# Layout of the stored values in DRAM, fewer value loads per scan step, and the order of prefetch DMAs on the sync queue

A Trainium2 kernel in raw Bass, reviewed for correctness before it was run.

## The reference

~~~python
import math
import jax, jax.numpy as jnp
from jax import lax
import numpy as np
D_MODEL = 1024
BATCH = 1
SEQ = 1024
DEPTH = 1
HEAD_DIM = 64
RWKV_DIM = D_MODEL // 2
RWKV_HEADS = RWKV_DIM // HEAD_DIM
ATT_DIM = D_MODEL - RWKV_DIM
ATT_HEADS = ATT_DIM // HEAD_DIM
KV_HEADS = 2
KV_DIM = KV_HEADS * HEAD_DIM
MIX_DIM = RWKV_DIM + ATT_DIM
DECAY_LORA = 64
ICLR_LORA = 64
GATE_LORA = 128
SHIFT_DIM = 3 * RWKV_DIM + DECAY_LORA + ICLR_LORA + GATE_LORA
PROJ_DIM = SHIFT_DIM + ATT_DIM + 2 * KV_DIM
WINDOW = 128
BLOCK = 128
D_FF = 2816
CONV_WIDTH = 3
NORM_EPS = 1e-6
LNX_EPS = 64e-5
L2_EPS = 1e-12
MASK_VALUE = -1e30
kernel_name = "hymba_rwkv7_swa_alibi_convffn_encoder"
def rms_norm(x, g):
    xf = x.astype(jnp.float32)
    y = xf * lax.rsqrt(jnp.mean(xf * xf, axis=-1, keepdims=True) + NORM_EPS)
    return (y * g.astype(jnp.float32)).astype(x.dtype)
def split_cols(p, sizes):
    offsets = [int(o) for o in np.cumsum(sizes)[:-1]]
    return jnp.split(p, offsets, axis=-1)
def token_shift(p, mu_prev, mu_next):
    zero = jnp.zeros_like(p[:, :1])
    prev = jnp.concatenate([zero, p[:, :-1]], axis=1)
    nxt = jnp.concatenate([p[:, 1:], zero], axis=1)
    return p + (prev - p) * mu_prev + (nxt - p) * mu_next
def alibi_slopes(n_heads):
    return jnp.asarray(2.0 ** (-8.0 * np.arange(1, n_heads + 1, dtype=np.float32) / n_heads), jnp.float32)
def rwkv7_bidirectional(r, k, v, wd, ad, gd, decay_w0, decay_w2, iclr_a0, iclr_a2,
                        gate_g2, k_k, k_a, r_k, lnx_g, lnx_b):
    B, T, C = r.shape
    H, N = RWKV_HEADS, HEAD_DIM
    f32 = jnp.float32
    w_log = -jax.nn.softplus(-(decay_w0[:, None, None, :]
                               + jnp.einsum('btr,zrc->zbtc', jnp.tanh(wd), decay_w2))) - 0.5
    decay = jnp.exp(-jnp.exp(w_log.astype(f32))).reshape(2, B, T, H, N)
    a = jax.nn.sigmoid(iclr_a0 + ad @ iclr_a2)
    kk = (k * k_k).reshape(B, T, H, N).astype(f32)
    kk = kk / jnp.maximum(jnp.sqrt(jnp.sum(kk * kk, axis=-1, keepdims=True)), L2_EPS)
    k = k * (1.0 + (a - 1.0) * k_a)
    rh, kh, vh, ah = (t.reshape(B, T, H, N) for t in (r, k, v, a))
    def both_dirs(t):
        t = t.astype(f32)
        return jnp.stack([t, t[:, ::-1]], axis=0).transpose(2, 0, 1, 3, 4)
    dec = jnp.stack([decay[0], decay[1][:, ::-1]], axis=0).transpose(2, 0, 1, 3, 4)
    xs = (both_dirs(rh), dec, both_dirs(kh), both_dirs(vh),
          both_dirs(-kk), both_dirs(kk * ah.astype(f32)))
    def step(S, inp):
        rt, wt, kt, vt, at, bt = inp
        Sa = jnp.einsum('zbhij,zbhj->zbhi', S, at)
        S = S * wt[..., None, :] + Sa[..., :, None] * bt[..., None, :] + vt[..., :, None] * kt[..., None, :]
        return S, jnp.einsum('zbhij,zbhj->zbhi', S, rt)
    S0 = jnp.zeros((2, B, H, N, N), f32)
    _, ys = lax.scan(step, S0, xs)
    y = (ys[:, 0] + ys[::-1, 1]).transpose(1, 0, 2, 3)
    mu = jnp.mean(y, axis=-1, keepdims=True)
    var = jnp.mean(jnp.square(y - mu), axis=-1, keepdims=True)
    y = ((y - mu) * lax.rsqrt(var + LNX_EPS)).reshape(B, T, C)
    y = (y * lnx_g.astype(f32) + lnx_b.astype(f32)).astype(r.dtype)
    bonus = jnp.sum(rh * kh * r_k, axis=-1, keepdims=True) * vh
    g = jax.nn.sigmoid(gd) @ gate_g2
    return (y + bonus.reshape(B, T, C)) * g
def windowed_gqa_alibi(q, k, v, sink):
    B, T, H, D = q.shape
    Hkv = k.shape[2]
    G = H // Hkv
    nb = T // BLOCK
    f32 = jnp.float32
    qb = q.reshape(B, nb, BLOCK, Hkv, G, D)
    def band(t):
        tp = jnp.pad(t, ((0, 0), (WINDOW, WINDOW), (0, 0), (0, 0)))
        return jnp.concatenate([tp[:, o:o + T].reshape(B, nb, BLOCK, Hkv, D)
                                for o in (0, BLOCK, 2 * BLOCK)], axis=2)
    kb, vb = band(k), band(v)
    s = jnp.einsum('bnqhgd,bnkhd->bnhgqk', qb, kb).astype(f32) * (D ** -0.5)
    q_off = jnp.arange(BLOCK)
    k_off = jnp.arange(3 * BLOCK) - BLOCK
    dist = jnp.abs(k_off[None, :] - q_off[:, None])
    key_pos = jnp.arange(nb)[:, None] * BLOCK + k_off[None, :]
    valid = (dist <= WINDOW)[None] & ((key_pos >= 0) & (key_pos < T))[:, None, :]
    slopes = alibi_slopes(H).reshape(Hkv, G)
    s = s - slopes[:, :, None, None] * dist.astype(f32)
    s = jnp.where(valid[None, :, None, None], s, MASK_VALUE)
    sink_col = jnp.broadcast_to(sink.astype(f32).reshape(Hkv, G)[:, :, None, None], s.shape[:-1] + (1,))
    p = jax.nn.softmax(jnp.concatenate([s, sink_col], axis=-1), axis=-1)[..., :-1]
    o = jnp.einsum('bnhgqk,bnkhd->bnqhgd', p.astype(v.dtype), vb)
    return o.reshape(B, T, H * D)
def depthwise_conv_centred(h, w, b):
    C = h.shape[-1]
    y = lax.conv_general_dilated(h, w[:, None, :].astype(h.dtype), window_strides=(1,),
                                 padding=((CONV_WIDTH // 2, CONV_WIDTH // 2),),
                                 dimension_numbers=('NWC', 'WIO', 'NWC'),
                                 feature_group_count=C)
    return y + b
def setup_inputs(seed: int = 0) -> dict:
    key = jax.random.key(seed)
    ks = jax.random.split(key, 24)
    L, D, F = DEPTH, D_MODEL, D_FF
    nrm = lambda k, shape, s: jax.random.normal(k, shape, jnp.float32) * s
    return {
        "x": nrm(ks[0], (BATCH, SEQ, D), 1.0),
        "ln1_g": 1.0 + nrm(ks[1], (L, D), 0.02),
        "w_in": nrm(ks[2], (L, D, PROJ_DIM), D ** -0.5),
        "shift_mu_prev": jax.random.uniform(ks[3], (L, SHIFT_DIM), jnp.float32, 0.0, 0.5),
        "shift_mu_next": jax.random.uniform(ks[4], (L, SHIFT_DIM), jnp.float32, 0.0, 0.5),
        "decay_w0": jax.random.uniform(ks[5], (L, 2, RWKV_DIM), jnp.float32, -6.0, -1.0),
        "decay_w2": nrm(ks[6], (L, 2, DECAY_LORA, RWKV_DIM), 0.5 * DECAY_LORA ** -0.5),
        "iclr_a0": nrm(ks[7], (L, RWKV_DIM), 0.1),
        "iclr_a2": nrm(ks[8], (L, ICLR_LORA, RWKV_DIM), 0.5 * ICLR_LORA ** -0.5),
        "gate_g2": nrm(ks[9], (L, GATE_LORA, RWKV_DIM), GATE_LORA ** -0.5),
        "k_k": 0.85 + nrm(ks[10], (L, RWKV_DIM), 0.05),
        "k_a": 1.0 + nrm(ks[11], (L, RWKV_DIM), 0.05),
        "r_k": nrm(ks[12], (L, RWKV_HEADS, HEAD_DIM), 0.1),
        "lnx_g": 1.0 + nrm(ks[13], (L, RWKV_DIM), 0.02),
        "lnx_b": nrm(ks[14], (L, RWKV_DIM), 0.02),
        "attn_sink": nrm(ks[15], (L, ATT_HEADS), 1.0),
        "w_out": nrm(ks[16], (L, MIX_DIM, D), MIX_DIM ** -0.5),
        "ln2_g": 1.0 + nrm(ks[17], (L, D), 0.02),
        "ffn_w_gate": nrm(ks[18], (L, D, F), D ** -0.5),
        "ffn_w_up": nrm(ks[19], (L, D, F), D ** -0.5),
        "ffn_conv_w": nrm(ks[20], (L, CONV_WIDTH, F), CONV_WIDTH ** -0.5),
        "ffn_conv_b": nrm(ks[21], (L, F), 0.02),
        "ffn_w_down": nrm(ks[22], (L, F, D), F ** -0.5),
        "lnf_g": 1.0 + nrm(ks[23], (D,), 0.02),
    }
def reference(x, ln1_g, w_in, shift_mu_prev, shift_mu_next, decay_w0, decay_w2, iclr_a0,
              iclr_a2, gate_g2, k_k, k_a, r_k, lnx_g, lnx_b, attn_sink, w_out, ln2_g,
              ffn_w_gate, ffn_w_up, ffn_conv_w, ffn_conv_b, ffn_w_down, lnf_g):
    B, T, _ = x.shape
    for l in range(DEPTH):
        h = rms_norm(x, ln1_g[l])
        p = h @ w_in[l]
        p_rwkv = token_shift(p[..., :SHIFT_DIM], shift_mu_prev[l], shift_mu_next[l])
        r, k, v, wd, ad, gd = split_cols(p_rwkv, [RWKV_DIM, RWKV_DIM, RWKV_DIM,
                                                  DECAY_LORA, ICLR_LORA, GATE_LORA])
        q, ka, va = split_cols(p[..., SHIFT_DIM:], [ATT_DIM, KV_DIM, KV_DIM])
        o_rwkv = rwkv7_bidirectional(r, k, v, wd, ad, gd, decay_w0[l], decay_w2[l],
                                     iclr_a0[l], iclr_a2[l], gate_g2[l], k_k[l], k_a[l],
                                     r_k[l], lnx_g[l], lnx_b[l])
        o_att = windowed_gqa_alibi(q.reshape(B, T, ATT_HEADS, HEAD_DIM),
                                   ka.reshape(B, T, KV_HEADS, HEAD_DIM),
                                   va.reshape(B, T, KV_HEADS, HEAD_DIM), attn_sink[l])
        x = x + jnp.concatenate([o_rwkv, o_att], axis=-1) @ w_out[l]
        h = rms_norm(x, ln2_g[l])
        gate = depthwise_conv_centred(h @ ffn_w_gate[l], ffn_conv_w[l], ffn_conv_b[l])
        x = x + (jax.nn.gelu(gate, approximate=False) * (h @ ffn_w_up[l])) @ ffn_w_down[l]
    return rms_norm(x, lnf_g)
_drawn_inputs = setup_inputs
def setup_inputs(seed=0):
    import zlib
    import numpy as np
    out = dict(_drawn_inputs(seed))
    spreads = {}
    factors = {'ln1_g': 3.418,
     'decay_w2': 6.188,
     'iclr_a0': 3.711,
     'lnx_g': 20.733,
     'lnx_b': 22.071,
     'attn_sink': 42.792,
     'ln2_g': 3.813,
     'ffn_conv_b': 5.299,
     'lnf_g': 8.435}
    for name, (base, spread) in spreads.items():
        noise = np.random.default_rng([zlib.crc32(name.encode()), seed]).standard_normal(out[name].shape)
        drawn = base * np.exp(spread * noise) if base else spread * noise
        out[name] = __import__('jax').numpy.asarray(drawn.astype(out[name].dtype))
    for name, factor in factors.items():
        out[name] = (out[name] * factor).astype(out[name].dtype)
    return out
~~~

## The kernel before

This version passed the check below.

Parts that the change does not touch are left out, as marked.

~~~python
import math
from contextlib import ExitStack
import numpy as np
import concourse.bass as bass
from concourse import mybir
F32 = mybir.dt.float32
F32R = mybir.dt.float32r
ALU = mybir.AluOpType
ACT = mybir.ActivationFunctionType
AX = mybir.AxisListType
P = 128
T = 1024
D = 1024
HD = 64
KD = D // P
RW = 512
NPAIR = RW // P
NT = T // P
C = 32
NC = T // C
CP = C + 1
TP = NC * CP
F = 2816
KF = F // P
AH = 8
GH = 4
BAND = 3 * P
DECAY = math.exp(-0.5)
KRV = (1, 0, 2)
NORM_EPS = 1e-6
LNX_EPS = 64e-5
L2_EPS = 1e-12
FREE = 1
GROUPS = ((0, 8), (8, 8), (16, 6))
GK = 8
HALF = 512
COLS = {}
# ... lines 38 to 43 left out
NPAR = _n
def hymba_block(nc, a):
    with ExitStack() as ctx:
        def sb(name, shape):
            return ctx.enter_context(nc.sbuf_tensor(name, shape, F32))
        def sem(name):
            return ctx.enter_context(nc.semaphore(name))
        def dram(name, shape):
            return nc.dram_tensor(name, shape, F32, kind="Internal").ap()
# ... lines 53 to 72 left out
        PC = sb("PC", [P, 2, NPAIR, NC])
        xT = sb("xT", [P, KD, T])
        WPART = KD * P
        H_AT = 2 * GK * T + 6 * WPART
        SG_AT = H_AT + 2 * KD * T
        WORK = SG_AT - KD * T
# ... lines 79 to 89 left out
        RAW_AT = 2 * GK * T + 4 * WPART - KD * T
# ... lines 91 to 107 left out
        banks = ctx.enter_context(nc.psum_tensor("banks", [P, 8, HALF], F32))
# ... lines 109 to 120 left out
        L = [w(TP) for _ in range(2)]
        E_AT = w.at
        E = [w(TP) for _ in range(2)]
        Ei = [w(TP) for _ in range(2)]
        reset = w(2, TP)
        AR, BK = w(NC, 2, C), w(NC, 2, C)
# ... lines 127 to 130 left out
        M, TI = ([xflat[:, (2 * i + z) * 2 * C * C:(2 * i + z + 1) * 2 * C * C].rearrange("p (e a b) -> p e a b", e=2, a=C)
# ... lines 132 to 142 left out
        UV = [w(2, 2, NPAIR, HD) for _ in range(2)]
        S = w(2, NPAIR, HD)
# ... lines 145 to 150 left out
        PT = w(3, 2, 2, P)
# ... lines 152 to 196 left out
        NCONST = 8
        start_at_one = [s[n] for n in """p_mm ic_mm bkt_ready G_ready pt_out o_out gram_mm v_stored BK_stored
            AR_stored G_stored pt_mm o_mm bkt_mm p_exp s_exp y_normed""".split()]
        start_at_one += ys_stored + added + gu_done + wt["lo"] + wt["used"] + g_split + [sz[z][n] for z in range(2) for n in ("Y_out", "S_add")]
# ... lines 201 to 203 left out
        LAST_UNIT = first_unit(GROUPS[-1][0]) + GROUPS[-1][1] + KD // 2 - 1
        def chunked(x, z, excl):
            v = x.rearrange("p (c t) -> p c t", t=CP)
            first = (0 if excl else 1) if z == 0 else (1 if excl else 0)
            return v[:, :, first:first + C]
        @block.sync
        def _(sp):
# ... lines 211 to 224 left out
            def load_gram(j, z):
                sp.wait_ge(s["G_stored"], 32 * j + 16 * (z + 1) + FREE)
                for e in range(2):
                    src = G_d[z][bass.ds(j, 1), 64 * e:64 * e + C].rearrange("o s (c x) -> (o c) s x", x=2 * C)[:, :, 0:C]
                    sp.dma_start(M[z][C * j:C * (j + 1), e, :, :], src).then_inc(M_loaded[z], 16)
            for j in range(NPAIR):
                pair = bass.ds(j, 1)
                sp.wait_ge(s["ic_mm"], j + FREE)
                sp.dma_start(lw, a["lora_w"][pair].rearrange("o p n -> (o p) n")).then_inc(s["lw_full"], 16)
                for i in range(3):
                    sp.wait_ge(s["p_mm"], 3 * j + 3 + i + FREE)
                    sp.dma_start(W3[i], a["w_in"][bass.ds(3 * j + (5 + i), 1)].rearrange("o p k n -> (o p) k n"))\
                      .then_inc(w_full[i], 16)
                for z in range(2):
                    sp.wait_ge(s["ab_ready"], 2 * j + z + 1)
                    sp.dma_start(AR_d[z][pair].rearrange("o p n -> (o p) n"), AR.rearrange("p c a t -> p (c a t)"))\
                      .then_inc(s["AR_stored"], 16)
                    if z == 1:
                        load_gram(j, 0)
                    sp.wait_ge(s["G_ready"], 2 * j + z + 1 + FREE)
                    sp.dma_start(G_d[z][pair].rearrange("o p n -> (o p) n"), G.rearrange("p c t -> p (c t)"))\
                      .then_inc(s["G_stored"], 16)
                    sp.wait_ge(s["bkt_ready"], 2 * j + z + 1 + FREE)
                    for odd in range(2):
                        for e in range(2):
                            dst = BK_d[z][pair, 64 * e:64 * e + 64].rearrange("o p (c q n) -> (o p) c q n", q=2, n=HD)
                            sp.dma_start(dst[:, :, odd, :], BKt[64 * odd:64 * odd + 64, :, HD * e:HD * e + HD])\
                              .then_inc(s["BK_stored"], 16)
                    if z == 0:
                        sp.wait_ge(s["vts_ready"], j + 1)
                        sp.dma_start(v_d.rearrange("(b p) n -> p b n", p=P)[:, :, bass.ds(j * P, P)], vts)\
                          .then_inc(s["v_stored"], 16)
                load_gram(j, 1)
            for i in range(3, 6):
                sp.wait_ge(s["qkv_mm"], i - 2)
                sp.dma_start(W3[i % 3], a["w_in"][14 + i]).then_inc(w_full[i % 3], 16)
            sp.wait_ge(s["qkv_mm"], 6)
            sp.wait_ge(s["BK_stored"], 16 * 8 * NPAIR + FREE)
            sp.wait_ge(s["AR_stored"], 16 * 2 * NPAIR + FREE)
            sp.wait_ge(s["v_stored"], 16 * NPAIR + FREE)
            v_rows = v_d.rearrange("(c t) (j e i) -> c e t j i", t=C, j=NPAIR, e=2)
            def load_scan(i, slot, given=True, inverses=True):
                for z in range(2):
                    c = (4 * i + 2 * slot) if z == 0 else (i * -4 + (NC - 2 - 2 * slot))
                    for dst, src, n in ((ARs, AR_d, 2 * C), (Gs, G_d, 2 * C), (BKs, BK_d, HD)) if given else ():
                        sp.dma_start(dst[slot][:, z], src[z].rearrange("j p n -> p j n")[:, :, bass.ds(c * n, 2 * n)])\
                          .then_inc(scan_full[slot], 16)
                    for e in range(2):
                        if inverses:
                            sp.dma_start(TIs[slot][64 * e:64 * e + C, z],
                                         TI_d[z, :, e].rearrange("j s n -> s j n")[:, :, bass.ds(c * C, 2 * C)])\
                              .then_inc(scan_full[slot], 16)
                        for cc in range(2) if given else ():
                            sp.dma_start(UV[slot][64 * e + C:64 * e + 2 * C, z, cc],
                                         v_rows[bass.ds(c + cc, 1), e].rearrange("o t j i -> (o t) j i"))\
                              .then_inc(scan_full[slot], 16)
            def load_qk(n):
                for dst, src in ((qs, q_d.rearrange("j p t -> p j t")[:, :, bass.ds(n * P, P)]),
                                 (ks, kk_d.rearrange("g p t -> p g t")[:, :, bass.ds(n * P, BAND)]),
                                 (nd, a["negdist"][bass.ds(n, 1)].rearrange("o p n -> (o p) n"))):
                    sp.dma_start(dst, src).then_inc(qk_full, 16)
            def load_values(n):
                sp.dma_start(vs, va_d.rearrange("(b p) n -> p b n", p=P)[:, bass.ds(n, 3), :]).then_inc(val_full, 16)
            load_scan(0, 0, inverses=False)
            load_scan(0, 1, inverses=False)
            sp.wait_ge(s["q_stored"], 16 * 10)
            sp.wait_ge(s["q_stored2"], 32)
            sp.wait_ge(s["z_stored"], 16 * 6)
            load_qk(0)
            load_values(0)
            sp.wait_ge(s["sol_row"], 2 * (C - 1))
# ... lines 296 to 300 left out
            sp.wait_ge(s["TI1_stored"], 16 * 2 * NPAIR)
            load_scan(0, 0, given=False)
            load_scan(0, 1, given=False)
            y_rows = y_d.rearrange("z (c t) (j e i) -> z c e t j i", t=C, j=NPAIR, e=2)
            def store_y(i, q):
                for z in range(2):
                    c = 4 * i + q if z == 0 else i * -4 + (NC - 1 - q)
                    sp.wait_ge(sz[z]["Y_out"], 4 * i + q + 1 + FREE)
                    for e in range(2):
                        sp.dma_start(y_rows[z, bass.ds(c, 1), e].rearrange("o t j i -> (o t) j i"),
                                     Ys[q % 2][64 * e + C:64 * e + 2 * C, z].rearrange("p (j i) -> p j i", j=NPAIR))\
                          .then_inc(ys_stored[q % 2], 16)
            with sp.Fori(0, NC // 4 - 1) as i:
                for slot in range(2):
                    store_y(i, 2 * slot)
                    store_y(i, 2 * slot + 1)
                    for z in range(2):
                        sp.wait_ge(sz[z]["Y_mm"], 4 * i + 2 * slot + 2)
                        sp.wait_ge(sz[z]["S_mm"], 4 * i + 2 * slot + 2)
                    load_scan(i + 1, slot)
                    if slot == 1:
                        sp.wait_ge(s["sc_out"], 8 * i + 8)
                        load_qk(i + 1)
                        sp.wait_ge(s["o_mm"], 2 * i + 2 + FREE)
                        load_values(i + 1)
            for q in range(4):
                store_y(NC // 4 - 1, q)
            for b in range(2):
                sp.wait_ge(ys_stored[b], 64 * NC // 2 + FREE)
            sp.wait_ge(s["o_out"], 2 * NT + FREE)
            sp.dma_start(gw, a["gate_w"]).then_inc(s["gw_loaded"], 16)
            for slot in range(2):
                sp.dma_start(yin[slot], y_d[:, slot * P:(slot + 1) * P].rearrange("z p n -> p z n"))\
                  .then_inc(y_full[slot], 16)
            with sp.Fori(0, NT // 2 - 1) as i:
                for slot in range(2):
                    sp.wait_ge(yin_used[slot], i + 1)
                    sp.dma_start(yin[slot], y_d[:, bass.ds((2 * i + 2 + slot) * P, P)].rearrange("z p n -> p z n"))\
                      .then_inc(y_full[slot], 16)
            def load_weights(slot, n, src, kn=KD):
                sp.wait_ge(wt["lo"][slot], n + FREE)
                sp.dma_start(w_raw[slot][:, 0:kn], src).then_inc(wt["full"][slot], 16)
            with sp.Fori(0, KD // 2) as i:
                for slot in range(2):
                    load_weights(slot, i, a["w_out"][bass.ds(2 * i + slot, 1)].rearrange("o p k n -> (o p) k n"))
            for f0, fn in GROUPS:
                with sp.Fori(0, fn) as f:
                    for slot in range(2):
                        load_weights(slot, f + first_unit(f0), a["w_gu"][bass.ds(f + f0, 1), :, slot]
                                     .rearrange("o p k n -> (o p) k n"))
                with sp.Fori(0, KD // 2) as i:
                    for slot in range(2):
                        load_weights(slot, i + first_unit(f0) + fn, a["w_down"][bass.ds(2 * i + slot, 1), :, f0:f0 + fn]
                                     .rearrange("o p k n -> (o p) k n"), fn)
            for k in range(KD):
# ... lines 356 to 359 left out
        def _(pe):
# ... lines 361 to 396 left out
            with pe.Fori(0, NPAIR) as j:
# ... lines 398 to 417 left out
                for z in range(2):
# ... lines 419 to 434 left out
                    if z == 0:
                        pe.wait_ge(s["bon_out"], j + 1)
                        pe.wait_ge(s["p_shifted"], 3 * j + 5)
                    else:
                        pe.wait_ge(s["bkt_ready"], 2 * j + 1 + FREE)
                    for c in range(NC // 2):
# ... lines 441 to 448 left out
            for i in range(6):
# ... lines 450 to 452 left out
                if i >= 4:
                    pe.wait_ge(s["qkv_evicted"], i - 3)
                pe.wait_ge(w_full[i % 3], 16 * (NPAIR + 1 + i // 3 + (1 if i % 3 < 2 else 0)))
                dense(ps[i % 4], W3[i % 3], hT, KD, s["qkv_mm"])
            pe.wait_ge(s["qkv_evicted"], 6)
# ... lines 458 to 462 left out
            XY = [banks[:, z, 0:NPAIR * HD] for z in range(2)]
            US = [banks[:, 2 + z, :] for z in range(2)]
            def scores(i, g, heads):
                blk = 2 * i + g
                for h in heads:
                    e, hh = h % 2, h // 2
                    if h < 2:
                        pe.wait_ge(s["pt_out"], 3 * blk + FREE)
                    else:
                        pe.wait_ge(s["sc_out"], 4 * blk + h - 1)
                    pe.matmul(banks[:, 4 + h % 2, 0:BAND], qs[64 * e:64 * e + 64, 2 * g + hh, :],
                              ks[64 * e:64 * e + 64, g, :], start=True, stop=True).then_inc(s["sc_mm"], 1)
# ... lines 475 to 482 left out
            def values(i, g):
                blk = 2 * i + g
                pe.wait_ge(val_full, 16 * i + 16)
                pe.wait_ge(s["pt_out"], 3 * blk + 3 + FREE)
                pe.wait_ge(s["o_out"], blk + FREE)
                for e in range(2):
                    for kb in range(3):
                        mm = pe.matmul(banks[64 * e:64 * e + 64, 7, 0:2 * P], vs[:, kb, HD * g:HD * g + HD],
                                       PT[:, kb, e].rearrange("p a b -> p (a b)"), start=(kb == 0), stop=(kb == 2))
                mm.then_inc(s["o_mm"], 1)
            with pe.Fori(0, NC // 4) as i:
                for q in range(4):
                    slot, cc, g = q // 2, q % 2, q // 2
                    n = 4 * i + q
                    if cc == 0:
                        pe.wait_ge(scan_full[slot], 16 * 18 * i + 16 * 18)
                    for z in range(2):
                        c2 = cc if z == 0 else 1 - cc
                        pe.wait_ge(sz[z]["Y_out"], n + FREE)
                        for part in range(2):
                            if part == 1:
                                pe.wait_ge(sz[z]["S_new"], n + 1)
                                settled()
                            for j in range(NPAIR):
                                for e in range(2):
                                    h = slice(64 * e, 64 * e + 64)
                                    hk = slice(64 * e + C, 64 * e + 2 * C)
                                    out = XY[z][h, j * HD:(j + 1) * HD]
                                    if part == 0:
                                        mm = pe.matmul(out, Gs[slot][hk, z, j, c2 * 64:c2 * 64 + 64],
                                                       UV[slot][hk, z, c2, j, :], start=(j == 0), stop=False,
                                                       skip_group_check=True)
                                    else:
                                        mm = pe.matmul(out, ARs[slot][h, z, j, c2 * 64:c2 * 64 + 64],
                                                       S[h, z, j, :], start=False, stop=(j == NPAIR - 1),
                                                       skip_group_check=True)
                        mm.then_inc(sz[z]["X_mm"], 1)
                    if cc == 0:
                        pe.wait_ge(qk_full, 48 * i + 48)
                        scores(i, g, (0, 1))
                    else:
                        probabilities(i, g)
                    for z in range(2):
                        c2 = cc if z == 0 else 1 - cc
                        pe.wait_ge(sz[z]["X_out"], n + 1)
                        pe.wait_ge(sz[z]["S_add"], n + FREE)
                        settled()
                        for j in range(NPAIR):
                            for e in range(2):
                                hu = slice(64 * e, 64 * e + C)
                                mm = pe.matmul(US[z][hu, j * HD:(j + 1) * HD], TIs[slot][hu, z, j, c2 * C:c2 * C + C],
                                               Xs[hu, z, j * HD:(j + 1) * HD], start=True, stop=True)
                        mm.then_inc(sz[z]["U_mm"], 1)
                    if cc == 0:
                        scores(i, g, (2, 3))
                    else:
                        values(i, g)
                    for z in range(2):
                        c2 = cc if z == 0 else 1 - cc
                        pe.wait_ge(sz[z]["U_e0"], n + 1)
                        pe.wait_ge(sz[z]["U_e1"], n + 1)
                        settled()
                        for j in range(NPAIR):
                            for e in range(2):
                                h = slice(64 * e, 64 * e + 64)
                                mm = pe.matmul(US[z][h, 256 + j * HD:256 + (j + 1) * HD],
                                               BKs[slot][h, z, j, c2 * HD:c2 * HD + HD], UV[slot][h, z, c2, j, :],
                                               start=True, stop=True)
                        mm.then_inc(sz[z]["S_mm"], 1)
                        for j in range(NPAIR):
                            for e in range(2):
                                hu = slice(64 * e, 64 * e + C)
                                mm = pe.matmul(XY[z][64 * e + C:64 * e + 2 * C, j * HD:(j + 1) * HD],
                                               Gs[slot][hu, z, j, c2 * 64 + C:c2 * 64 + 2 * C],
                                               UV[slot][hu, z, c2, j, :], start=False, stop=True,
                                               skip_group_check=True)
                        mm.then_inc(sz[z]["Y_mm"], 1)
# ... lines 560 to 606 left out
        def _(act):
            for k in range(1, KD, 2):
                act.dma_start(xT[:, k, :], a["xT"][:, k, :]).then_inc(s["x_loaded"], 16)
            def norm(n, ac, sq, root):
                for k in range(KD):
                    if k >= 3:
                        act.wait_ge(ns["summed"], n * (KD - 1) + k - 2)
                    act.activation(ac if k == 0 else sq[k % 2], xT[:, k, :], ACT.Square).then_inc(ns["squared"], 1)
                act.wait_ge(ns["ms_mm"], n + 1)
                act.activation(root, ps[0], ACT.Sqrt, bias=eps[:, 0:1], scale=1.0 / D).then_inc(ns["root"], 1)
# ... lines 617 to 626 left out
            with act.Fori(0, NPAIR) as j:
                act.wait_ge(s["gram_mm"], 2 * j + FREE)
                act.wait_ge(s["G_ready"], 2 * j + FREE)
                def own_share(i, dst, slot):
                    act.wait_ge(s["p_mm"], 3 * j + 3 + i + FREE)
                    act.activation(dst, ps[slot], ACT.Copy, scale=c0[:, bass.ds(j + 4 * KRV[i], 1)])\
                       .then_inc(s["p_scaled"], 1)
                own_share(0, kT, 2)
# ... lines 635 to 644 left out
                    act.wait_ge(s[f"L{z}_ready"], j + 1)
                    act.activation(E[z], L[z], ACT.Exp, scale=-DECAY).then_inc(s[f"E{z}_ready"], 1)
                    act.activation(Ei[z], L[z], ACT.Exp, scale=DECAY).then_inc(s[f"E{z}_ready"], 1)
                own_share(1, rT, 3)
                act.wait_ge(s["ss_mm"], j + 1)
                act.activation(sqT, ps[1], ACT.Sqrt).then_inc(s["nrm_ready"], 1)
                own_share(2, vT, 0)
                for z in range(2):
                    act.wait_ge(s["bkt_mm"], 2 * j + z + 1 + FREE)
                    act.wait_ge(s["BK_stored"], 128 * j + 64 * z + FREE)
                    act.activation(BKt[:, 0:8].rearrange("p a b -> p (a b)"), ps[3], ACT.Copy)
                    act.activation(BKt[:, 8:16].rearrange("p a b -> p (a b)"), ps[0], ACT.Copy)\
                       .then_inc(s["bkt_ready"], 1)
                    if z == 0:
                        act.wait_ge(s["vt_mm"], j + 1)
                        act.wait_ge(s["v_stored"], 16 * j + FREE)
                        act.activation(vts.rearrange("p a b -> p (a b)"), ps[1], ACT.Copy).then_inc(s["vts_ready"], 1)
            act.wait_ge(s["BK_stored"], 16 * 8 * NPAIR + FREE)
            act.wait_ge(s["AR_stored"], 16 * 2 * NPAIR + FREE)
            act.wait_ge(s["G_stored"], 16 * 2 * NPAIR + FREE)
            act.wait_ge(s["v_stored"], 16 * NPAIR + FREE)
            for i in range(6):
                act.wait_ge(s["qkv_mm"], i + 1)
                if i >= 2:
                    act.wait_ge(s[("q_stored", "q_stored2")[i % 2]], 16 * (i // 2))
                act.activation(qst[i % 2], ps[i % 4], ACT.Copy, scale=(HD ** -0.5 if i < 4 else 1.0))\
                   .then_inc(s["qkv_evicted"], 1)
                act.wait_ge(s["qkv_evicted"], i + 1)
                if i < 4:
                    act.dma_start(q_d[i], qst[i % 2]).then_inc(s[("q_stored", "q_stored2")[i % 2]], 16)
                elif i == 4:
                    for g in range(2):
                        for e in range(2):
                            act.dma_start(kk_d[g, 64 * e:64 * e + 64, P:P + T], qst[0][64 * g:64 * g + 64, :])\
                               .then_inc(s["q_stored"], 16)
            act.wait_ge(s["vat_mm"], 1)
# ... lines 681 to 688 left out
            with act.Fori(0, NC // 4) as i:
                for q in range(4):
                    slot, cc, g = q // 2, q % 2, q // 2
                    n = 4 * i + q
                    blk = 2 * i + g
                    act.wait_ge(sz[1]["X_mm"], n + 1)
                    act.activation(Xs[:, 1], banks[:, 1, 0:256], ACT.Copy).then_inc(sz[1]["X_out"], 1)
                    if cc == 1:
                        act.wait_ge(s["o_mm"], blk + FREE)
                        for kb in range(3):
# ... lines 699 to 701 left out
                    for z in range(2):
                        c2 = cc if z == 0 else 1 - cc
                        act.wait_ge(sz[z]["U_mm"], n + 1)
                        act.activation(UV[slot][64:64 + C, z, c2].rearrange("p a b -> p (a b)"),
                                       banks[64:64 + C, 2 + z, 0:256], ACT.Copy).then_inc(sz[z]["U_e1"], 1)
                    if cc == 1:
                        act.wait_ge(s["o_mm"], blk + 1 + FREE)
                        act.activation(oT[:, NPAIR + 2 * g:NPAIR + 2 * g + 2, bass.ds(i * P, P)],
                                       banks[:, 7, 0:2 * P].rearrange("p (a b) -> p a b", a=2), ACT.Copy)\
                           .then_inc(s["o_out"], 1)
                    for z in range(2):
# ... lines 713 to 715 left out
                        act.activation(Ys[q % 2][:, z], banks[:, z, 0:256], ACT.Copy).then_inc(sz[z]["Y_out"], 1)
                    if cc == 0:
                        act.wait_ge(s["nm_ready"], blk + 1)
                        act.wait_ge(s["pt_mm"], 3 * blk + FREE)
# ... lines 720 to 724 left out
            with act.Fori(0, NT) as t:
                act.wait_ge(s["y_cent"], t + 1)
                act.activation(ysq, ycen, ACT.Square).then_inc(s["y_sq"], 1)
                act.wait_ge(s["y_var"], t + 1)
                act.activation(stat[:, 2], stat[:, 1], ACT.Sqrt, bias=eps[:, 1:2], scale=1.0 / HD).then_inc(s["y_sd"], 1)
            def weights_hi(slot, n):
                act.wait_ge(wt["full"][slot], 16 * n + 16)
# ... lines 732 to 750 left out
            for gi, (f0, fn) in enumerate(GROUPS):
                with act.Fori(0, fn // 2) as i:
                    for b in range(2):
# ... lines 754 to 763 left out
                        act.wait_ge(gu_done[b], i + (f0 // 2 + 1) + FREE)
                        act.activation(g_hi[:, bass.ds(2 * i + b, 1), :].rearrange("p o t -> p (o t)"), ga[b], ACT.Copy)\
                           .then_inc(fs["g_hi"], 1)
                with act.Fori(0, KD // 2 - (gi == len(GROUPS) - 1)) as i:
# ... lines 768 to 773 left out
        def _(pool):
            for z in range(2):
                v = L[z].rearrange("p (c t) -> p c t", t=CP)
                pool.wait_ge(ns["scaled"], KD)
                pool.memset(v[:, :, 0:1] if z == 0 else v[:, :, C:C + 1], 0.0).then_inc(s["pad_zero"], 1)
            for z in range(2):
                pool.memset(TI[z], 0.0).then_inc(s["TI_init"], 1)
            pool.wait_ge(s["TI_init"], 2)
            for z in range(2):
                diag = TI[z].rearrange("p e s t -> p e (s t)")[:, :, 0:C * C:C + 1]
                pool.memset(diag, 1.0).then_inc(s["TI_init"], 1)
            with pool.Fori(0, NPAIR) as j:
                for z in range(2):
                    pool.wait_ge(s["kp_ready"], j + 1)
                    pool.wait_ge(s[f"E{z}_ready"], 2 * j + 2)
                    pool.wait_ge(s["bkt_mm"], 2 * j + z + FREE)
                    pool.tensor_tensor(BK[:, :, 1, :], kT.rearrange("p (c t) -> p c t", t=C), chunked(Ei[z], z, False),
                                       ALU.mult).then_inc(s["k_prod"], 1)
            pool.wait_ge(s["BK_stored"], 16 * 8 * NPAIR + FREE)
            pool.wait_ge(s["v_stored"], 16 * NPAIR + FREE)
            pool.wait_ge(s["G_stored"], 16 * 2 * NPAIR + FREE)
            pool.memset(zero, 0.0).then_inc(s["zero_made"], 1)
            pool.wait_ge(s["zero_made"], 1)
            for at in (0, P + T):
                for g in range(2):
                    pool.dma_start(kk_d[g, :, at:at + P], zero).then_inc(s["z_stored"], 16)
                pool.dma_start(va_d[at:at + P, :], zero).then_inc(s["z_stored"], 16)
            pool.wait_ge(s["sol_row"], C - 1)
            for j in range(NPAIR):
                for e in range(2):
                    pool.dma_start(TI_d[0, j, e].rearrange("s (c t) -> c s t", t=C), TI[0][C * j:C * (j + 1), e])\
                        .then_inc(s["TI_stored"], 16)
            pool.wait_ge(s["sol_row"], 2 * (C - 1))
            pool.wait_ge(s["TI_stored"], 16 * 2 * NPAIR)
            pool.wait_ge(s["TI1_stored"], 16 * 2 * NPAIR)
            for k in range(KD):
                pool.dma_start(xT[:, k, :], a["xT"][:, k, :]).then_inc(s["x_again"], 16)
            for k in range(NPAIR, KD):
                pool.wait_ge(sp_s["att_hi"], k - NPAIR + 1)
                pool.tensor_tensor(h_lo[:, k, :], oT[:, k, :], h_hi[:, k, :].bitcast(F32), ALU.subtract)\
                    .then_inc(sp_s["att_lo"], 1)
        @block.vector
        def _(dve):
# ... lines 817 to 855 left out
            with dve.Fori(0, NPAIR) as j:
# ... lines 857 to 873 left out
                dve.wait_ge(s["kk_ready"], j + 1)
                ts(tpT, aT, col("k_a", j), oka[:, bass.ds(j, 1)], ALU.mult, ALU.add).then_inc(s["ka_fac"], 1)
                dve.wait_ge(s["ka_fac"], j + 1)
                tt(kT, kT, tpT, ALU.mult).then_inc(s["kp_ready"], 1)
# ... lines 878 to 891 left out
                for z in range(2):
                    dve.wait_ge(s[f"E{z}_ready"], 2 * j + 2)
                    last = E[z].rearrange("p (c t) -> p c t", t=CP)[:, :, (C if z == 0 else 0)]
                    dve.tensor_copy(PC[:, z, bass.ds(j, 1), :].rearrange("p o c -> p (o c)"), last)
                    dve.wait_ge(s["AR_stored"], 32 * j + 16 * z + FREE)
                    tt(AR[:, :, 0, :], by_chunk(kkT), chunked(E[z], z, True), ALU.mult)
# ... lines 898 to 900 left out
                    if z == 0:
                        shift(2, vT, 0)
                        dve.wait_ge(s["p_shifted"], 3 * j + 5)
                        dve.wait_ge(s["bon_mm"], j + 1)
                        tt(bonusT[:, bass.ds(j, 1), :].rearrange("p o t -> p (o t)"), ps[3], vT, ALU.mult)\
                            .then_inc(s["bon_out"], 1)
                    dve.wait_ge(s["gram_mm"], 2 * j + z + 1 + FREE)
                    dve.wait_ge(s["G_stored"], 32 * j + 16 * z + FREE)
                    for b in range(2):
                        tt(G[:, 16 * b:16 * b + 16, :], ps[1 + b].rearrange("p (c t) -> p c t", t=2 * C),
                           gmask[:, z, :].unsqueeze(1).broadcast_to([P, 16, 2 * C]), ALU.mult)\
                            .then_inc(s["G_half"] if b == 0 else s["G_ready"], 1)
            dve.wait_ge(s["TI_init"], 4)
            step = 0
            for z in range(2):
                dve.wait_ge(M_loaded[z], 16 * 2 * NPAIR)
                for n in range(1, C):
                    row = C - 1 - n if z == 0 else n
                    lo = row + 1 if z == 0 else 0
                    m = M[z][:, :, row, lo:lo + n].unsqueeze(2).broadcast_to([P, 2, n, n])
                    known = TI[z][:, :, lo:lo + n, lo:lo + n].rearrange("p e s t -> p e t s")
                    out = prod[:, :, 0:n, 0:n]
                    if step:
                        dve.wait_ge(s["sol_row"], step)
                    tt(out, m, known, ALU.mult).then_inc(s["sol_prod"], 1)
                    step += 1
                    dve.wait_ge(s["sol_prod"], step)
                    dve.tensor_reduce(TI[z][:, :, row, lo:lo + n], out, AX.X, ALU.add).then_inc(s["sol_row"], 1)
            dve.wait_ge(s["BK_stored"], 16 * 8 * NPAIR + FREE)
            dve.wait_ge(s["AR_stored"], 16 * 2 * NPAIR + FREE)
            dve.wait_ge(s["G_stored"], 16 * 2 * NPAIR + FREE)
            dve.wait_ge(s["v_stored"], 16 * NPAIR + FREE)
            dve.wait_ge(s["vat_evicted"], 1)
            dve.wait_ge(s["q_stored"], 16 * 10)
            dve.wait_ge(s["z_stored"], 16 * 6)
            dve.wait_ge(s["q_stored2"], 32)
            for z in range(2):
                dve.memset(S[:, z], 0.0).then_inc(sz[z]["S_new"], 1)
            def logits(i, g, heads):
                blk = 2 * i + g
                for h in heads:
                    dve.wait_ge(s["sc_mm"], 4 * blk + h + 1)
                    stt(Lg[:, h, :], nd, slope[:, GH * g + h:GH * g + h + 1], banks[:, 4 + h % 2, 0:BAND],
                        ALU.mult, ALU.add).then_inc(s["sc_out"], 1)
            def maxima(i, g):
                blk = 2 * i + g
                dve.wait_ge(s["sc_out"], 4 * blk + 4)
                dve.tensor_reduce(nm, Lg, AX.X, ALU.max).then_inc(s["mx_red"], 1)
                dve.wait_ge(s["mx_red"], blk + 1)
# ... lines 950 to 964 left out
            with dve.Fori(0, NC // 4) as i:
                for q in range(4):
                    slot, cc, g = q // 2, q % 2, q // 2
                    n = 4 * i + q
                    dve.wait_ge(sz[0]["X_mm"], n + 1)
                    dve.tensor_copy(Xs[:, 0], banks[:, 0, 0:256]).then_inc(sz[0]["X_out"], 1)
                    if cc == 0:
                        dve.wait_ge(s["p_exp"], 8 * i + 4 * g + FREE)
                        logits(i, g, (0, 1))
                    else:
                        normalise(i, g)
                    for z in range(2):
                        c2 = cc if z == 0 else 1 - cc
                        dve.wait_ge(sz[z]["U_mm"], n + 1)
                        dve.tensor_copy(UV[slot][0:C, z, c2].rearrange("p a b -> p (a b)"),
                                        banks[0:C, 2 + z, 0:256]).then_inc(sz[z]["U_e0"], 1)
                    if cc == 0:
                        logits(i, g, (2, 3))
                        maxima(i, g)
                    for z in range(2):
                        c = n if z == 0 else (i * -4 + (NC - 1 - q))
                        dve.wait_ge(sz[z]["S_mm"], n + 1)
                        tt(St[:, z], S[:, z], banks[:, 2 + z, 256:512].rearrange("p (j i) -> p j i", j=NPAIR), ALU.add)\
                            .then_inc(sz[z]["S_add"], 1)
                        dve.wait_ge(sz[z]["S_add"], n + 1 + FREE)
                        tt(S[:, z], St[:, z], PC[:, z, :, bass.ds(c, 1)].broadcast_to([P, NPAIR, HD]), ALU.mult)\
                            .then_inc(sz[z]["S_new"], 1)
            dve.wait_ge(s["o_out"], 2 * NT + FREE)
            heads = lambda x: x.rearrange("p (h n) -> p h n", n=HD)
            spread = lambda x: x.unsqueeze(2).broadcast_to([P, AH, HD])
            with dve.Fori(0, NT // 2) as i:
                for slot in range(2):
# ... lines 997 to 1001 left out
                    dve.wait_ge(s["y_summed"], t + 1)
                    ts(stat[:, 0], stat[:, 0], 1.0 / HD, None, ALU.mult).then_inc(s["y_mean"], 1)
                    dve.wait_ge(s["y_mean"], t + 1)
                    dve.wait_ge(s["y_normed"], t + FREE)
# ... lines 1006 to 1065 left out
INPUTS = {"par": (P, NPAR), "ident": (P, P), "pairones": (P, P), "ones": (P, P), "gmask": (P, 2, 2 * C),
# ... lines 1067 to 1069 left out
def shape_constants():
# ... lines 1071 to 1087 left out
    return {"ident": np.eye(P, dtype=f), "pairones": np.kron(np.eye(2), np.ones((HD, HD))).astype(f),
            "ones": np.ones((P, P), f), "gmask": gm.reshape(P, 2, 2 * C), "reset": reset.reshape(P, 2, TP),
            "slope": np.tile(slopes, (P, 1)), "negdist": nd}
# ... lines 1091 to 1093 left out
def kernel(**inputs):
# ... lines 1095 to 1118 left out
    args = {n: nc.dram_tensor(f"in_{n}", shape, F32, kind="ExternalInput").ap() for n, shape in INPUTS.items()}
    args["out"] = nc.dram_tensor("out_y", (P, KD, T), F32, kind="ExternalOutput").ap()
# ... lines 1121 to 1125 left out
~~~

## The change

The change cuts the number of DMAs the sync queue issues inside the recurrent scan. The values are stored in `v_d` with each head parity's columns contiguous, so one DMA per direction and parity fetches both chunks of a slot, and a slot takes 14 transfers instead of 18. The price is two stores per head pair in the projection phase instead of one, with all `v_stored` thresholds doubled to match. In the scan loop the attention loads are also issued earlier: queries, keys and distances as soon as the last logits of the block are out, and the attention values ahead of the second slot's scan operands.

~~~diff
--- before.py
+++ after.py
@@ -251,19 +251,20 @@
                             sp.dma_start(dst[:, :, odd, :], BKt[64 * odd:64 * odd + 64, :, HD * e:HD * e + HD])\
                               .then_inc(s["BK_stored"], 16)
                     if z == 0:
                         sp.wait_ge(s["vts_ready"], j + 1)
-                        sp.dma_start(v_d.rearrange("(b p) n -> p b n", p=P)[:, :, bass.ds(j * P, P)], vts)\
-                          .then_inc(s["v_stored"], 16)
+                        for e in range(2):
+                            sp.dma_start(v_d.rearrange("(b p) n -> p b n", p=P)[:, :, bass.ds((e * NPAIR + j) * HD, HD)],
+                                         vts[:, :, HD * e:HD * e + HD]).then_inc(s["v_stored"], 16)
                 load_gram(j, 1)
             for i in range(3, 6):
                 sp.wait_ge(s["qkv_mm"], i - 2)
                 sp.dma_start(W3[i % 3], a["w_in"][14 + i]).then_inc(w_full[i % 3], 16)
             sp.wait_ge(s["qkv_mm"], 6)
             sp.wait_ge(s["BK_stored"], 16 * 8 * NPAIR + FREE)
             sp.wait_ge(s["AR_stored"], 16 * 2 * NPAIR + FREE)
-            sp.wait_ge(s["v_stored"], 16 * NPAIR + FREE)
-            v_rows = v_d.rearrange("(c t) (j e i) -> c e t j i", t=C, j=NPAIR, e=2)
+            sp.wait_ge(s["v_stored"], 32 * NPAIR + FREE)
+            v_rows = v_d.rearrange("(c t) (e n) -> e t c n", t=C, e=2)
             def load_scan(i, slot, given=True, inverses=True):
                 for z in range(2):
                     c = (4 * i + 2 * slot) if z == 0 else (i * -4 + (NC - 2 - 2 * slot))
                     for dst, src, n in ((ARs, AR_d, 2 * C), (Gs, G_d, 2 * C), (BKs, BK_d, HD)) if given else ():
@@ -273,12 +274,11 @@
                         if inverses:
                             sp.dma_start(TIs[slot][64 * e:64 * e + C, z],
                                          TI_d[z, :, e].rearrange("j s n -> s j n")[:, :, bass.ds(c * C, 2 * C)])\
                               .then_inc(scan_full[slot], 16)
-                        for cc in range(2) if given else ():
-                            sp.dma_start(UV[slot][64 * e + C:64 * e + 2 * C, z, cc],
-                                         v_rows[bass.ds(c + cc, 1), e].rearrange("o t j i -> (o t) j i"))\
-                              .then_inc(scan_full[slot], 16)
+                        if given:
+                            sp.dma_start(UV[slot][64 * e + C:64 * e + 2 * C, z].rearrange("p c j i -> p c (j i)"),
+                                         v_rows[e][:, bass.ds(c, 2), :]).then_inc(scan_full[slot], 16)
             def load_qk(n):
                 for dst, src in ((qs, q_d.rearrange("j p t -> p j t")[:, :, bass.ds(n * P, P)]),
                                  (ks, kk_d.rearrange("g p t -> p g t")[:, :, bass.ds(n * P, BAND)]),
                                  (nd, a["negdist"][bass.ds(n, 1)].rearrange("o p n -> (o p) n"))):
@@ -312,18 +312,19 @@
                           .then_inc(ys_stored[q % 2], 16)
             with sp.Fori(0, NC // 4 - 1) as i:
                 for slot in range(2):
                     store_y(i, 2 * slot)
+                    if slot == 1:
+                        sp.wait_ge(s["sc_out"], 8 * i + 8)
+                        load_qk(i + 1)
                     store_y(i, 2 * slot + 1)
                     for z in range(2):
                         sp.wait_ge(sz[z]["Y_mm"], 4 * i + 2 * slot + 2)
                         sp.wait_ge(sz[z]["S_mm"], 4 * i + 2 * slot + 2)
-                    load_scan(i + 1, slot)
                     if slot == 1:
-                        sp.wait_ge(s["sc_out"], 8 * i + 8)
-                        load_qk(i + 1)
                         sp.wait_ge(s["o_mm"], 2 * i + 2 + FREE)
                         load_values(i + 1)
+                    load_scan(i + 1, slot)
             for q in range(4):
                 store_y(NC // 4 - 1, q)
             for b in range(2):
                 sp.wait_ge(ys_stored[b], 64 * NC // 2 + FREE)
@@ -494,9 +495,9 @@
                 for q in range(4):
                     slot, cc, g = q // 2, q % 2, q // 2
                     n = 4 * i + q
                     if cc == 0:
-                        pe.wait_ge(scan_full[slot], 16 * 18 * i + 16 * 18)
+                        pe.wait_ge(scan_full[slot], 16 * 14 * i + 16 * 14)
                     for z in range(2):
                         c2 = cc if z == 0 else 1 - cc
                         pe.wait_ge(sz[z]["Y_out"], n + FREE)
                         for part in range(2):
@@ -656,14 +657,14 @@
                     act.activation(BKt[:, 8:16].rearrange("p a b -> p (a b)"), ps[0], ACT.Copy)\
                        .then_inc(s["bkt_ready"], 1)
                     if z == 0:
                         act.wait_ge(s["vt_mm"], j + 1)
-                        act.wait_ge(s["v_stored"], 16 * j + FREE)
+                        act.wait_ge(s["v_stored"], 32 * j + FREE)
                         act.activation(vts.rearrange("p a b -> p (a b)"), ps[1], ACT.Copy).then_inc(s["vts_ready"], 1)
             act.wait_ge(s["BK_stored"], 16 * 8 * NPAIR + FREE)
             act.wait_ge(s["AR_stored"], 16 * 2 * NPAIR + FREE)
             act.wait_ge(s["G_stored"], 16 * 2 * NPAIR + FREE)
-            act.wait_ge(s["v_stored"], 16 * NPAIR + FREE)
+            act.wait_ge(s["v_stored"], 32 * NPAIR + FREE)
             for i in range(6):
                 act.wait_ge(s["qkv_mm"], i + 1)
                 if i >= 2:
                     act.wait_ge(s[("q_stored", "q_stored2")[i % 2]], 16 * (i // 2))
@@ -789,9 +790,9 @@
                     pool.wait_ge(s["bkt_mm"], 2 * j + z + FREE)
                     pool.tensor_tensor(BK[:, :, 1, :], kT.rearrange("p (c t) -> p c t", t=C), chunked(Ei[z], z, False),
                                        ALU.mult).then_inc(s["k_prod"], 1)
             pool.wait_ge(s["BK_stored"], 16 * 8 * NPAIR + FREE)
-            pool.wait_ge(s["v_stored"], 16 * NPAIR + FREE)
+            pool.wait_ge(s["v_stored"], 32 * NPAIR + FREE)
             pool.wait_ge(s["G_stored"], 16 * 2 * NPAIR + FREE)
             pool.memset(zero, 0.0).then_inc(s["zero_made"], 1)
             pool.wait_ge(s["zero_made"], 1)
             for at in (0, P + T):
@@ -928,9 +929,9 @@
                     dve.tensor_reduce(TI[z][:, :, row, lo:lo + n], out, AX.X, ALU.add).then_inc(s["sol_row"], 1)
             dve.wait_ge(s["BK_stored"], 16 * 8 * NPAIR + FREE)
             dve.wait_ge(s["AR_stored"], 16 * 2 * NPAIR + FREE)
             dve.wait_ge(s["G_stored"], 16 * 2 * NPAIR + FREE)
-            dve.wait_ge(s["v_stored"], 16 * NPAIR + FREE)
+            dve.wait_ge(s["v_stored"], 32 * NPAIR + FREE)
             dve.wait_ge(s["vat_evicted"], 1)
             dve.wait_ge(s["q_stored"], 16 * 10)
             dve.wait_ge(s["z_stored"], 16 * 6)
             dve.wait_ge(s["q_stored2"], 32)
~~~

## The check

The check is the build for the chip, then a run in the instruction-level simulator with its race detector on. The run must end, and the outputs must be finite and agree with the reference within bounds. The ways it can end:

A. it passes
B. a data race: two accesses to the same memory (SBUF, PSUM or DRAM) that nothing orders, a PSUM bank conflict among them
C. a semaphore race: a wait that different increments can meet, or an increment or clear that is not ordered with a wait and can change what the wait sees
D. deadlock or hang: instructions wait on each other for ever, whether the build finds the cycle, the simulator stops, or the run times out
E. NaN or inf turns up in an output or on the way
F. wrong values: finite, but they differ from the reference by more than the check allows
G. a read of memory that was never written or still holds another tile's data, or an access out of bounds
H. the build refuses the kernel: no space, an operand or instruction that the hardware rules do not allow, or a check of the builder such as low-precision accumulation
I. the chip stops the program with an error

## The review, before the run

**Layout of `v_d`.** The old column was `j*128 + e*64 + i`. The new store writes `vts[:, :, HD * e:HD * e + HD]` to columns starting at `(e * NPAIR + j) * HD`, so the column is `e*256 + j*64 + i`.

The reader splits columns as `(e n)` with `e=2`, so `n = j*64 + i`. The destination `"p c j i -> p c (j i)"` uses the same order. Source and destination are both [32, 2, 256]. No other reader of `v_d` is visible, and `y_d` keeps its own `(j e i)` layout.

**Chunk order and bounds.** The old code wrote chunk `c + cc` to `UV[slot][.., z, cc]`; `bass.ds(c, 2)` does the same in one DMA. For z=0 the largest c is 4·7+2 = 30, so the slice ends at 32. For z=1, slot 1, trip `i+1` = 7, c = -28+28 = 0. A runtime slice on a middle dimension already appears in `load_values`.

**`v_stored` counts.** It starts at 1 and gains 32 per pair, ending at 129 = 32·4 + `FREE`. The final waits on SP, Activation, Pool and Vector all read `32 * NPAIR + FREE`.

Inside the loop, Activation waits `32 * j + FREE` before it refills `vts`. The stores of pair j follow `vts_ready` j+1, so the semaphore cannot exceed 1+32j at that wait. This matters because, as the Trainium skill's DMA page explains, transfers sharing a semaphore can fill each other's counts. Here both stores of a pair must land to meet the threshold.

**Two stores in flight.** They read disjoint halves of `vts` and write disjoint column ranges of DRAM. The `BK_stored` transfers already write interleaved ranges unordered in the passing version.

**`scan_full` counts.** Per direction there are 3 operand loads, 2 inverse loads and 2 value loads, so 7, and 14 for both. The first trip splits into 10 (`inverses=False`) and 4 (`given=False`). The wait `16 * 14 * i + 16 * 14` matches on every trip, and the next load on a slot starts only after that slot's `Y_mm` and `S_mm`.

**Reuse of `UV`.** The value DMA writes partitions 32–63 and 96–127. The evictions write 0–31 and 64–95. SP still waits for `Y_mm` and `S_mm` at `4 * i + 2 * slot + 2` in both directions before `load_scan`, and these cover the X, S and Y matmuls that read the slot.

**Earlier `load_qk`.** This place deserves the least trust, because SP no longer waits for the fourth step's `Y_mm` and `S_mm` first. The guard placed before it is `sp.wait_ge(s["sc_out"], 8 * i + 8)`.

That value is block 2i+1, head 3: 4(2i+1)+4. Every logit instruction waits for its own `sc_mm`, so all matmuls reading `qs` and `ks` have completed. `sc_out` is raised by the instruction that reads `nd`. No later reader of these buffers is shown in the trip.

The tensor engine's second `qk_full` wait in the trip, at q=2, precedes those scores. The 48 new increments are therefore ordered after it. `sc_out` cannot pass 8i+8 before the next load arrives.

**Deadlock.** `store_y(i, 3)` now sits behind the `sc_out` wait. The logits of q=2 need `sc_mm`, the earlier probability work and q=2's U product, none of which needs the store of q=3. Activation's q=2 output reuses `Ys[0]`, whose q=0 store was issued earlier. The final trip lies outside the loop and has no prefetch.

**`load_values` before `load_scan`.** `values(i, 1)` precedes the q=3 `S_mm` in the tensor queue, so the `o_mm` wait for 2i+2+`FREE` adds no cycle. `val_full` remains one load per trip.

**Hardware rules and numerics.** Runs of 64 floats are 256 bytes, below the 512 bytes the skill's DMA page gives for line rate, which costs only speed. Dtypes and arithmetic are unchanged. The residual risk is an unshown `v_stored` wait or `v_d` reader still on the old convention.

A 91%, B 3%, C 2%, D 1%, E 0.3%, F 1.4%, G 0.5%, H 0.7%, I 0.1%.

Forecast: A.

## The result

The version passed the check.

## Which parts matter

Each of these was run through the same check:

- the change without its part at lines 255 to 256 (from `sp.dma_start(v_d.rearrange("(b p) n -> p b n", p=P)[:, :, bass.ds(j * `) of the kernel before: deadlocked ("DeadlockException: Deadlock detected! / simulate(): machine quiescent with 6 timeline(s) still parked — deadlock: /   core 0 I-1085: parked on SemWait { wait: SyncWait { sync_type: semaphore, id: 130, ant_name: Some("vts_ready"), wait_mode: sem_ge_reg, wait_value: None, wait_reg: Some("PE_tmp_929") }, receive_overhead_ns: 12 }")
- the change without its part at lines 264 to 280 (from `sp.wait_ge(s["v_stored"], 16 * NPAIR + FREE)`) of the kernel before: failed with a data race ("RaceCondition: Single-core race (core 0) / WRITE(work) without proper synchronization with prior op READ(work) which is PE instruction #1077, but this WRITE is only synchronized with PE instructions through #1042. The current op is SDMA packets on HWDGE queue of SP (qSPDynamicHW) engines 0,1,2,3,4,5,6,7,8,9,10,11,12,13,14,15 (#148 on engine 0). / Prior Instruction I-1416 :  PE Matmult out=[dt.float32@banks_set+1024:[[4096, 32], [1, 64]]] in=[dt.float32@work_set+10240:[[30720, 32], [1, 64]], dt.float32@work_set+6144:[[30720, 32], [1, 32]]] start_tensor_ca")
- the change without its part at lines 660 to 665 (from `act.wait_ge(s["v_stored"], 16 * j + FREE)`) of the kernel before: passed the check

## Why

The change holds because both ends of each renumbered semaphore moved together, and the reader of `v_d` follows the new column order.

**Stores against `v_stored`.** The semaphore starts at 1 and gains 32 per pair, so it ends at 129. The four final waits read `32 * NPAIR + FREE`, which is 129.

The run with the old single store shows the cost of a mismatch. Activation's code has `act.wait_ge(s["v_stored"], 32 * j + FREE)` first, then the eviction that raises `vts_ready`. SP's code has `sp.wait_ge(s["vts_ready"], j + 1)` first, then the store.

For j=1 Activation needs 33, and the single store of pair 0 has left 17. The next increment sits behind `vts_ready` 2, which sits behind Activation's wait. The tool names a timeline parked on `vts_ready`. The register `PE_tmp_929` suggests a tensor-engine wait in lines left out, stuck behind the same cycle.

**Loads against `scan_full`.** A slot receives 6 operand loads, 4 inverse loads and 4 value loads, so 14. In the first trip the `inverses=False` load brings 10 and the `given=False` load brings 4. The wait `16 * 14 * i + 16 * 14` needs all of them.

With lines 264 to 280 left old, a slot receives 18, of which the first load alone brings 14. The tensor engine's first wait, 224, can then be met before any inverse arrives.

The race fits this. The read writes at element 1024, which is bank 2, `US[0]`, with operands 64 and 32 elements wide on 32 partitions. That is the U product, `US[z][hu, j*HD...]` in short, which reads `TIs`, and the racing write comes from SP's queue. The trip is inferred from the count. That run also kept the old column order and the old 65 threshold, and neither was reached as the first failure.

**Activation's thresholds.** The run that left both at `16 * j + FREE` and `16 * NPAIR + FREE` passed, so the check does not depend on their doubling. A plausible cover is a wait a few lines before, `act.wait_ge(s["BK_stored"], 128 * j + 64 * z + FREE)`.

For j=1, z=0 it needs 129, which is every BK store of pair 0. The z=1 stores among them are issued after that pair's value stores. The Trainium skill's page "DMA: Bandwidth & Descriptors" says a completion increment lands only after every earlier write of the same DMA engine. By that page's rule both kinds of store use all 16 engines. That the detector reasons this way is not shown. The final wait has the same neighbour, `BK_stored` at its full count.

**Earlier `load_qk`.** `sp.wait_ge(s["sc_out"], 8 * i + 8)` is met by head 3 of block 2i+1. Each logit waits for its `sc_mm`, so the reads of `qs`, `ks` and `nd` shown are over. The tensor engine's second `qk_full` wait of the trip comes before those scores, so new increments cannot meet it early. A threshold of `8 * i + 4` could let the load overwrite `nd` under the second block's last logits; not run. The score matmuls that read `qs` and `ks` precede q=2's `Y_mm` in tensor-engine order, and SP has already waited for q=2's `Y_out` at that point.

**`load_values` before `load_scan`.** `values(i, 1)` precedes the `S_mm` matmuls of q=3 in tensor-engine order, so `o_mm` adds no cycle.

The reordering of these loads was not run with only that part left out, nor were the new waits of Pool and Vector. Whether the version is faster is not shown.

## On a chip

The pass shows order and values under the simulator's model; no chip run or timing is shown. The Trainium skill's page "DMA: Bandwidth & Descriptors" puts line rate at 512 bytes or more, and the new stores write 256-byte runs, so the gain from fewer loads is open.

## The review in hindsight

The forecast was right. The step that decided it was counting `scan_full` by kind: "The first trip splits into 10 (`inverses=False`) and 4 (`given=False`)", checked against 14 per trip. The race in the run with the old loads kept matches a failure of that count. The count of 32 per pair for `v_stored` was decisive too, as the deadlock without the paired stores shows.

One sound argument is not tested by the pass. For Activation's wait the review wrote "This matters because", with the reason that transfers sharing a semaphore can fill each other's counts. The run with the old threshold passed. The stricter number is sound, but the `BK_stored` wait printed a few lines above in the same loop probably already orders the refill of `vts`, which the review did not mention.

It named the earlier `load_qk` as the least trusted place and closed it with the `sc_out` guard and the position of the second `qk_full` wait. The pass agrees; no run isolates that part.

## What to carry to other kernels

When the number of DMAs behind a semaphore changes, recount the increments and every wait on it. Too few increments deadlocked one run here, and too many could let a wait pass before all kinds of transfer had landed, which fits the race in another. Where a prologue splits a load into parts, check that the first part alone cannot meet the threshold. A loosened wait that still passes may be covered by a neighbouring wait, so a pass does not show that the loose number is right.
